# A change to a kernel

A Trainium2 kernel in raw Bass. Each change is traced through the code before it is run; then its result is given, and at the end why.

## The inputs

From the reference program:

~~~python
D_MODEL = 1024
BATCH = 1
SEQ = 1024
DEPTH = 2
N_META = 16
CONV_WIDTH = 4
NORM_EPS = 1e-6
RG_WIDTH = 2 * D_MODEL
RG_BLOCK = 256
RG_BLOCKS = RG_WIDTH // RG_BLOCK
RG_C = 8.0
DN_HEAD_DIM = 128
DN_QK_HEADS = D_MODEL // DN_HEAD_DIM
DN_V_HEADS = 2 * DN_QK_HEADS
DN_QK_WIDTH = DN_QK_HEADS * DN_HEAD_DIM
DN_V_WIDTH = DN_V_HEADS * DN_HEAD_DIM
DN_CONV_CH = 2 * DN_QK_WIDTH + DN_V_WIDTH
DN_PROJ = DN_CONV_CH + DN_V_WIDTH + 4 * DN_V_HEADS
CHUNK = 64
N_A_LAYERS = (DEPTH + 1) // 2
N_B_LAYERS = DEPTH // 2
kernel_name = "hybrid_rglru_gdn_meta_encoder"
_drawn_inputs = setup_inputs
def setup_inputs(seed: int = 0) -> dict:
    key = jax.random.key(seed)
    ks = jax.random.split(key, 16)
    nrm = jax.random.normal
    f32 = jnp.float32
    a0 = jax.random.uniform(ks[8], (N_A_LAYERS, 2, RG_WIDTH), f32, 0.9, 0.999)
    dt = jax.random.uniform(ks[13], (N_B_LAYERS, 2, DN_V_HEADS), f32, 0.001, 0.1)
    return {
        "x": nrm(ks[0], (BATCH, SEQ, D_MODEL), f32),
        "meta_tokens": nrm(ks[1], (N_META, D_MODEL), f32),
        "norm_w": 1.0 + 0.1 * nrm(ks[2], (DEPTH, 2, D_MODEL), f32),
        "rg_w_in": nrm(ks[3], (N_A_LAYERS, D_MODEL, 2 * RG_WIDTH), f32) * D_MODEL ** -0.5,
        "rg_conv_w": nrm(ks[4], (N_A_LAYERS, CONV_WIDTH, RG_WIDTH), f32) * CONV_WIDTH ** -0.5,
        "rg_conv_b": 0.01 * nrm(ks[5], (N_A_LAYERS, RG_WIDTH), f32),
        "rg_gate_w": nrm(ks[6], (N_A_LAYERS, 2, 2, RG_BLOCKS, RG_BLOCK, RG_BLOCK), f32) * RG_BLOCK ** -0.5,
        "rg_gate_b": 0.1 * nrm(ks[7], (N_A_LAYERS, 2, 2, RG_BLOCKS, RG_BLOCK), f32),
        "rg_lambda": jnp.log(a0) - jnp.log1p(-a0),
        "rg_w_out": nrm(ks[9], (N_A_LAYERS, RG_WIDTH, D_MODEL), f32) * RG_WIDTH ** -0.5,
        "dn_w_in": nrm(ks[10], (N_B_LAYERS, D_MODEL, DN_PROJ), f32) * D_MODEL ** -0.5,
        "dn_conv_w": nrm(ks[11], (N_B_LAYERS, CONV_WIDTH, DN_CONV_CH), f32) * CONV_WIDTH ** -0.5,
        "dn_a_log": jnp.log(jax.random.uniform(ks[12], (N_B_LAYERS, 2, DN_V_HEADS), f32, 1.0, 16.0)),
        "dn_dt_bias": jnp.log(jnp.expm1(dt)),
        "dn_norm_w": 1.0 + 0.1 * nrm(ks[14], (N_B_LAYERS, DN_HEAD_DIM), f32),
        "dn_w_out": nrm(ks[15], (N_B_LAYERS, DN_V_WIDTH, D_MODEL), f32) * DN_V_WIDTH ** -0.5,
    }
def setup_inputs(seed=0):
    import zlib
    import numpy as np
    out = dict(_drawn_inputs(seed))
    spreads = {}
    factors = {}
    for name, (base, spread) in spreads.items():
        noise = np.random.default_rng([zlib.crc32(name.encode()), seed]).standard_normal(out[name].shape)
        drawn = base * np.exp(spread * noise) if base else spread * noise
        out[name] = __import__('jax').numpy.asarray(drawn.astype(out[name].dtype))
    for name, factor in factors.items():
        out[name] = (out[name] * factor).astype(out[name].dtype)
    return out
~~~

## The kernel

This version passes the check below. Parts that the changes do not touch are left out, as marked.

~~~python
import math
from contextlib import ExitStack
import numpy as np
import concourse.bass as bass
from concourse import mybir
F32 = mybir.dt.float32
F32R = mybir.dt.float32r
ALU = mybir.AluOpType
ACT = mybir.ActivationFunctionType
P = 128
D = 1024
KT = D // P
SEQ, META = 1024, 16
T = SEQ + META
CH = 104
NC = T // CH
PIECES = [(0, 416), (416, 416), (832, 208)]
EVEN = [(0, 348), (348, 346), (694, 346)]
# ... lines 19 to 24 left out
V_HEADS = 16
EPS = 1e-6
LEVELS = 7
UNIT = KT * P
FIRST_COLUMNS = (W // 2, 0, W, W + P)
A_CONV, A_GATEB = 0, 64
B_NORM, B_CONVB, B_LAM, B_DNNORM = 0, 32, 48, 80
class Phase(ExitStack):
# ... lines 33 to 36 left out
    def semaphore(self, name):
        self.sems.append(self.enter_context(self.nc.semaphore(name)))
        return self.sems[-1]
    @property
    def passed(self):
        if not self._passed:
            self._passed.append(self.semaphore("passed"))
        return self._passed[0]
    def counter(self, name, per=0, start=1, ahead=0, given=0):
        self.counters.append(Sem(self.semaphore(name), per, start, ahead, given))
        return self.counters[-1]
# ... lines 48 to 59 left out
    def __exit__(self, *exc):
        self.programs.__exit__(*exc)
        if exc[0] is None:
            with self.nc.Block() as block:
                @block.gpsimd
                def _(e):
# ... lines 66 to 74 left out
    def __init__(self, sem, per=0, start=1, ahead=0, given=0):
        self.sem, self.per, self.start, self.ahead, self.given = sem, per, start, ahead, given
    def at(self, n, k):
        return n * self.per + (self.start + self.ahead + k)
def build(nc, x, meta_tokens, norm_w, rg_w_in, rg_conv_w, rg_conv_b, rg_gate_w, rg_gate_b, rg_lambda,
          rg_w_out, dn_w_in, dn_conv_w, dn_a_log, dn_dt_bias, dn_norm_w, dn_w_out, out):
    with ExitStack() as top:
        def sb(stack, name, shape, dt=F32, **side):
            return stack.enter_context(nc.sbuf_tensor(name, shape, dt, **side))
# ... lines 84 to 87 left out
        h_dram = nc.dram_tensor("h_scratch", (KT, P, T), F32, kind="Internal").ap()
# ... lines 89 to 95 left out
        ps = top.enter_context(nc.psum_tensor("ps", [P, 8, 512], F32))
        c = {
            "ident": sb(top, "ident", [P, P]),
            "ones": sb(top, "ones", [P, P]),
            "upto": sb(top, "upto", [CH, 2, CH]),
            "after": sb(top, "after", [CH, 2, CH]),
            "gram_mask": sb(top, "gram_mask", [CH, 2, 2, CH]),
            "level_mask": sb(top, "level_mask", [CH, LEVELS, 2, P], mybir.dt.bfloat16),
# ... lines 104 to 114 left out
        with ExitStack() as s:
            yhi, ylo = tiles(sb(s, "rg_yhi", [P, KT, T], F32R)), twin(s, "rg_ylo", [P, KT, T])
            o_raw, ylo = (tiles(v) for v in ylo)
            room = weight_room(sb, s, "rg")
# ... lines 119 to 128 stand in the diff
        placed = lambda name, shape, at, dt=F32: nc.alloc_sbuf_tensor_at(name, shape, dt, offset=at)
        out_y, out_ysum, out_sq = (placed("out_" + name, shape, base + 4 * T * at)
                        for name, shape, at in (("y", [P, KT, T], 0), ("ysum", [P, T], KT), ("asq", [P, T], KT + 1)))
        with ExitStack() as s2:
            tables = sb(s2, "tables", [P, 5, 2 * NC * 16])
            t = {name: tables[0:P if name == "gt" else CH, i, :].rearrange("p (d k h) -> p d k h", d=2, k=NC)
                 for i, name in enumerate(("gc", "beta", "eg", "tail", "gt"))}
# ... lines 136 to 138 left out
            with ExitStack() as s:
                room = weight_room(sb, s, "dn")
                yhi, ylo = (tiles(sb(s, name, [P, KT, T], F32R)) for name in ("dn_yhi", "dn_ylo"))
                cols = dn_w_in[0].rearrange("(k p) m -> p k m", p=P)
                with s3:
                    with ExitStack() as s4:
                        ab = {"raw": sb(s4, "ab_raw", [P, KT, 4 * V_HEADS]),
                              "hi": sb(s4, "ab_hi", [P, KT, 4 * V_HEADS], F32R),
                              "lo": sb(s4, "ab_lo", [P, KT, 4 * V_HEADS], F32R),
                              "w": cols[:, :, 3 * W:3 * W + 4 * V_HEADS]}
                        norms(nc, sb, ps, c, "n1", h_dram, y, ysum, 1, 2, yhi, ylo, ab=ab,
                              lead=(room, [cols[:, :, at:at + P] for at in FIRST_COLUMNS]))
                dn_project(nc, sb, ps, c, t, yhi, ylo, room, dn_w_in, (dn_dt_bias, dn_a_log), rows_dram, qk_dram,
                           krow_dram, vrow_dram, z_dram, nq_dram)
            dn_chunks(nc, sb, ps, c, t, qk_dram, krow_dram, vrow_dram, z_dram, nq_dram, rows_dram, o_dram, dn_w_out,
                      placed, base, out_y[:, :, :], out_ysum[:, :], out_sq[:, :])
        with ExitStack() as s:
# ... lines 156 to 167 stand in the diff
        row_in = [sem(f"row_in{i}") for i in range(ROWS)]
# ... lines 169 to 174 stand in the diff
            loads = [
                (prow[A_CONV:A_CONV + 64, 0, :], rg_conv_w.rearrange("a j (t p) -> (a j t) p", p=P)),
                (prow[A_GATEB:A_GATEB + 64, 0, :],
                 rg_gate_b.rearrange("a d g n (t p) -> (a d g n t) p", p=P)),
                (prow[B_NORM:B_NORM + 32, 1, :], norm_w.rearrange("a b (k p) -> (a b k) p", p=P)),
                (prow[B_CONVB:B_CONVB + 16, 1, :], rg_conv_b.rearrange("a (t p) -> (a t) p", p=P)),
                (prow[B_LAM:B_LAM + 32, 1, :], rg_lambda.rearrange("a d (t p) -> (a d t) p", p=P)),
                (prow[B_DNNORM:B_DNNORM + 1, 1, :], dn_norm_w),
                (prow[:, 2, :], dn_conv_w.rearrange("a j (t p) -> (a j t) p", p=P)),
            ]
            for dst, src in loads:
                e.dma_start(dst, src).then_inc(par_in, 16)
            for k in range(NC):
# ... lines 188 to 193 stand in the diff
                else:
                    e.dma_start(hrow[:, k % ROWS, :], x[0, k * CH - META:(k + 1) * CH - META, :]) \
                        .then_inc(row_in[k % ROWS], 16)
        @block.gpsimd
        def _(e):
            count = [0]
            def then(ins):
                count[0] += 1
                ins.then_inc(masks, 1)
                e.wait_ge(masks, count[0])
            def select(view, op, fill, base, ch, pattern):
                then(e.affine_select(out=view, in_=view, compare_op=op, fill=fill, base=base,
                                     pattern=pattern, channel_multiplier=ch))
            then(e.memset(c["ident"][:, :], 0.0))
            e.affine_select(out=c["ident"][:, :], in_=c["ident"][:, :], compare_op=ALU.not_equal,
                            fill=1.0, base=0, pattern=[[-1, P]], channel_multiplier=1) \
# ... lines 210 to 214 left out
            for m in ("upto", "after"):
                then(e.memset(c[m][:, :, :], 1.0))
            select(c["upto"][:, 0, :], ALU.is_ge, 0.0, 0, -1, [[1, CH]])
            select(c["upto"][:, 1, :], ALU.is_ge, 0.0, 0, 1, [[-1, CH]])
            select(c["after"][:, 0, :], ALU.is_gt, 0.0, 0, 1, [[-1, CH]])
            select(c["after"][:, 1, :], ALU.is_gt, 0.0, 0, -1, [[1, CH]])
            gm = c["gram_mask"]
            then(e.memset(gm[:, :, 0, :], -1.0))
            then(e.memset(gm[:, :, 1, :], 1.0))
            select(gm[:, 0, 0, :], ALU.is_gt, 0.0, 0, -1, [[1, CH]])
# ... lines 225 to 244 stand in the diff
            e.wait_ge(par_in, 16 * 7)
            for k, rows in enumerate((P, 81, P)):
                ins = e.transpose(ps[:, 6, k * P:k * P + rows], prow[0:rows, k, :],
                                  c["ident"][0:rows, 0:rows])
            ins.then_inc(par_t, 1)
            def row_sums(k):
                e.wait_ge(diag_done, k + 1)
                e.matmul(ps[:, 4 + k // CPB, (k % CPB) * CH:(k % CPB + 1) * CH], c["ones"][0:CH, :], diag[:, k % 2, :],
                         start=True, stop=True).then_inc(row_sum, 1)
            for k in range(NC):
                slot = k % 2
                e.wait_ge(row_in[k % ROWS], 16 * (k // ROWS + 1 + (k % ROWS == 0)))
                if k >= 2:
                    e.wait_ge(row_free, k - 1)
                for b in range(KT):
                    o = ps[:, 2 * slot + b // 4, (b % 4) * CH:(b % 4 + 1) * CH]
                    ins = e.transpose(o, hrow[:, k % ROWS, b * P:(b + 1) * P], c["ident"][0:CH, 0:CH])
                ins.then_inc(row_t, 1)
                if k == 0:
                    e.wait_ge(masks, 2)
                    e.wait_ge(par_done, 3)
                else:
                    row_sums(k - 1)
            row_sums(NC - 1)
        @block.vector
        def _(e):
            for k in range(NC):
# ... lines 272 to 275 left out
                    e.tensor_scalar(c["rg_neg_half_c"][:, :], work[:, 3, :], 4.0, None, ALU.mult) \
                        .then_inc(dve_done, 1)
                    e.wait_ge(dve_done, n + 1)
                e.wait_ge(row_t, k + 1)
# ... lines 280 to 285 stand in the diff
            def then(ins):
                n[0] += 1
                ins.then_inc(par_done, 1)
                e.wait_ge(par_done, n[0])
            e.wait_ge(par_t, 1)
            e.wait_ge(masks, 6)
            par = c["par"]
            then(e.activation(par[:, 0, :], ps[:, 6, 0:P], ACT.Copy))
            then(e.activation(par[:, 1, 0:81], ps[:, 6, P:P + 81], ACT.Copy))
            then(e.activation(par[:, 2, :], ps[:, 6, 2 * P:3 * P], ACT.Copy))
            e.activation(c["rg_half_gateb"][:, :], par[:, 0, A_GATEB:A_GATEB + 64], ACT.Copy, scale=0.5)
            e.activation(c["half_dn_norm"][:, :], par[:, 1, B_DNNORM:B_DNNORM + 1], ACT.Copy, scale=0.5)
            lam = par[:, 1, B_LAM:B_LAM + 32]
            e.activation(tmp[:, 0, :], lam, ACT.Abs).then_inc(act_done, 1)
            e.wait_ge(act_done, 1)
            e.activation(tmp[:, 1, :], tmp[:, 0, :], ACT.Exp, scale=-1.0).then_inc(act_done, 1)
# ... lines 302 to 314 stand in the diff
        n[0] += 1
        ins.then_inc(done, 1)
        e.wait_ge(done, n[0])
    z, z2, p = at(0), at(1), at(2)
    then(e.tensor_scalar(z2, expo, 2.0, None, ALU.add))
    then(e.reciprocal(p, z2))
    then(e.tensor_tensor(z, expo, p, ALU.mult))
    then(e.tensor_tensor(z2, z, z, ALU.mult))
# ... lines 323 to 328 left out
def norms(nc, sb, ps, c, tag, h_dram, yt, ysum, post, pre, yhi, ylo, out=None, h=None, ab=None, first=None,
          lead=None):
    par = c["par"]
    with Phase(nc) as s:
        ht = sb(s, tag + "_h", [P, KT, T]) if h is None else h
# ... lines 334 to 337 left out
        ROWS = 4
        orow = sb(s, tag + "_orow", [CH, ROWS, D]) if out is not None else None
        groups = ((0, NC),) if out is None else ((0, NC // 2), (NC // 2, NC))
        sem = lambda n: s.semaphore(tag + n)
        h_in = [sem(f"h_in{k}") for k in range(KT)]
        squared, summed, ln_done, rn_done = sem("squared"), sem("summed"), sem("ln"), sem("rn")
        added, scaled, stored, hi_done, lo_done = (sem(x) for x in ("added", "scaled", "stored", "hi", "lo"))
        term = sem("term")
        w_in, w_hi, w_lo = [sem("w_in0"), sem("w_in1")], sem("w_hi"), sem("w_lo")
        w_next = sem("w_next")
        ab_in, ab_hi, ab_lo = (sem(x) for x in ("ab_in", "ab_hi", "ab_lo"))
        turned, row_done, out_done = sem("turned"), sem("row_done"), [sem(f"out{b}") for b in range(ROWS)]
        block = s.block()
# ... lines 351 to 359 stand in the diff
                e.dma_start(ab["raw"][:, :, :], ab["w"]).then_inc(ab_in, 16)
                for j in range(2):
                    e.dma_start(lead[0][0][:, j, :].rearrange("p (k m) -> p k m", k=KT), lead[1][j]) \
                        .then_inc(w_in[j], 16)
            for k in range(KT) if yt is not None else ():
                e.dma_start(ht[:, k, :], h_dram[k]).then_inc(h_in[k], 16)
            if yt is None:
                e.wait_ge(stored, 16 * KT)
            elif pre is not None:
                for k in range(KT):
                    e.wait_ge(added, k + 1)
                    e.dma_start(h_dram[k], ht[:, k, :]).then_inc(stored, 16)
                for j in range(2, 4):
                    e.wait_ge(w_lo, j - 1)
# ... lines 374 to 377 left out
            if out is not None:
                for k in range(NC):
                    e.wait_ge(row_done, k + 1)
                    if k == 0:
                        e.dma_start(out[0, 0:CH - META, :], orow[META:CH, 0, :]).then_inc(out_done[0], 16)
                    else:
                        e.dma_start(out[0, k * CH - META:(k + 1) * CH - META, :], orow[:, k % ROWS, :]) \
                            .then_inc(out_done[k % ROWS], 16)
                for b in range(ROWS):
                    e.wait_ge(out_done[b], 16 * len(range(b, NC, ROWS)))
        @block.scalar
        def _(e):
            for r, src in enumerate(rounds):
                for k in range(KT) if src is ht and not first else ():
# ... lines 392 to 395 left out
                    e.activation(sq[:, k % 2, :], src[:, k, :], ACT.Square).then_inc(squared, 1)
                if not first:
                    e.wait_ge(summed, r + KT if src is ht else 1)
                for src_, dst in halves(ps, 4 if first else 3 * r, rn[:, r % RN, :]):
                    e.activation(dst, src_, ACT.Ln, scale=1.0 / D, bias=c["eps"][:, 0:1]).then_inc(ln_done, 1)
                e.wait_ge(ln_done, 2 * (r + 1))
                e.activation(rn[:, r % RN, :], rn[:, r % RN, :], ACT.Exp, scale=-0.5).then_inc(rn_done, 1)
                if src is ht:
                    for k in range(KT):
                        e.wait_ge(scaled, k + 1)
                        e.activation(yhi[k], tmp[:, k % TMP, :], ACT.Copy).then_inc(hi_done, 1)
            if out is not None:
                for k in range(NC):
                    e.wait_ge(turned, k + 1)
                    if k >= ROWS:
                        e.wait_ge(out_done[k % ROWS], 16 * (k // ROWS))
                    e.activation(orow[:, k % ROWS, :].rearrange("p (a n) -> p a n", a=2),
                                 ps[0:CH, 4 + 2 * (k % 2):6 + 2 * (k % 2), :], ACT.Copy).then_inc(row_done, 1)
        @block.tensor
        def _(e):
            for r, src in enumerate(rounds):
                n = KT if src is ht else 1
                for k in range(n) if not first else ():
                    if src is ht:
                        e.wait_ge(squared, k + 1)
                    for i, (t0, tn) in enumerate(PIECES):
                        ins = e.matmul(ps[:, 3 * r + i, 0:tn], c["ones"][:, :],
# ... lines 423 to 428 stand in the diff
                e.wait_ge(w_lo, 1)
                e.wait_ge(ln_done, 4)
                for k in range(KT):
                    e.wait_ge(lo_done, k + 1)
                    for b, (t0, tn) in AB_PIECES:
                        o = ps[0:4 * V_HEADS, b, 0:tn]
                        e.matmul(o, ab["hi"][:, k, :], yhi[k][:, t0:t0 + tn], start=(k == 0), stop=False)
                        e.matmul(o, ab["hi"][:, k, :], ylo[k][:, t0:t0 + tn], start=False, stop=False)
                        e.matmul(o, ab["lo"][:, k, :], yhi[k][:, t0:t0 + tn], start=False, stop=(k == KT - 1))
                    cols = slice(k * P, (k + 1) * P)
# ... lines 439 to 453 left out
        def _(e):
            for r, src in enumerate(rounds):
                e.wait_ge(rn_done, r + 1)
                w = lambda j, k: par[:, 1, B_NORM + j * KT + k:B_NORM + j * KT + k + 1]
                if src is yt:
                    for i, (c0, c1) in enumerate(groups):
                        v = slice(c0 * CH, c1 * CH)
                        for k in range(KT):
# ... lines 462 to 465 left out
                            e.tensor_tensor(ht[:, k, v], ht[:, k, v], yt[:, k, v], ALU.add).then_inc(added, 1)
                else:
                    for k in range(KT + 1):
                        if k < KT:
                            if k >= TMP:
                                e.wait_ge(lo_done, k - TMP + 1)
                            e.scalar_tensor_tensor(tmp[:, k % TMP, :], ht[:, k, :], w(pre, k), rn[:, r % RN, :],
                                                   ALU.mult, ALU.mult).then_inc(scaled, 1)
                        if k:
                            e.wait_ge(hi_done, k)
                            e.tensor_tensor(ylo[k - 1], tmp[:, (k - 1) % TMP, :], yhi[k - 1], ALU.subtract) \
                                .then_inc(lo_done, 1)
        @block.gpsimd
        def _(e):
            if ab:
                e.wait_ge(ab_in, 16)
                e.tensor_copy(ab["hi"][:, :, :], ab["raw"][:, :, :]).then_inc(ab_hi, 1)
# ... lines 483 to 490 stand in the diff
                e.tensor_tensor(lo[:, j, :], raw[:, j, :], hi[:, j, :], ALU.subtract).then_inc(w_lo, 1)
def hold(e, passed):
    e.sem_inc(passed, 1)
def weight_room(sb, stack, tag, **side):
    return (sb(stack, tag + "_raw", [P, 2, UNIT], **side), sb(stack, tag + "_whi", [P, 2, UNIT], F32R, **side),
            sb(stack, tag + "_wlo", [P, 2, UNIT], F32R, **side))
class Weights:
    def __init__(self, nc, sb, s, tag, parts, act_units=0, ahead=0, room=None, come=0, given=None):
# ... lines 499 to 501 left out
        self.raw, self.hi, self.lo = room or weight_room(sb, s, tag)
# ... lines 503 to 507 left out
    def load(self, e, n, j, *pairs, gone=0):
        e.wait_ge(self.split.sem, self.split.at(n, j - 1 - gone))
        hold(e, self.passed)
        for view, src in pairs:
            e.dma_start(view(self.raw[:, j % 2, :]), src).then_inc(self.loaded[j % 2].sem, 16)
# ... lines 513 to 517 left out
    def split_unit(self, e, n, j, tile, used, hi_by_act=None, nth=None, gone=0):
# ... lines 519 to 522 left out
        else:
            before = 2 if j >= 4 and self.hi_done.per < len(self.parts) else 0
            hold(e, self.passed)
            e.tensor_copy(self.hi[:, slot, :], self.raw[:, slot, :]).then_inc(self.hi_done.sem, 1)
# ... lines 527 to 529 left out
    def hi_unit(self, e, n, j, tile, used, done, gone=0):
        self.wait_unit(e, n, j, tile, used, gone)
        e.activation(self.hi[:, j % 2, :], self.raw[:, j % 2, :], ACT.Copy).then_inc(done.sem, 1)
def project(e, ps, bank, wt, blocks, moving, first=True, last=True):
    end = len(blocks) - 1
    for k, ((slot, col), (mhi, mlo)) in enumerate(zip(blocks, moving)):
        whi, wlo = wt.hi[:, slot, col:col + P], wt.lo[:, slot, col:col + P]
        for i, (t0, tn) in enumerate(EVEN):
# ... lines 538 to 548 left out
def conv_taps(e, acc, xpad, weight, sem, n, base, these=(1, 2, 3)):
    for j in these:
        e.scalar_tensor_tensor(acc, xpad[:, j:j + T], weight(j), acc, ALU.mult, ALU.add) \
            .then_inc(sem.sem, 1)
        e.wait_ge(sem.sem, sem.at(n, base + j))
def rg_loop(nc, sb, ps, c, yhi, ylo, room, w_in, gate_w, o_dram, w_out, y, ysum, twin, o_raw):
    with Phase(nc) as s:
# ... lines 556 to 561 left out
        first_raw, o0 = twin(s, "o_first", [P, 2, T])
        both = lambda m: (m[:, 0, 0:T], m[:, 1, 0:T])
        o_rows = [both(o0), both(o1), both(o2), both(xhi), both(xlo), *zip(yhi, ylo), both(o13[:, 1]),
                  both(o13[:, 0]), both(o15)]
# ... lines 566 to 572 stand in the diff
        xhi_done, xlo_done = S("xhi", 2), S("xlo", 2)
        z_tanh, z_out = S("z_tanh", 4), S("z_out", 4, 3)
        gate_out = S("gate_out", 16)
        th_done, a_done, asq_done = S("th", 4), S("a", 4), S("asq", 4)
        v_done, u_done, s_done, b_done = S("v", 4), S("u", 4), S("s", 4), S("b", 4)
        scan, osum, odone = S("scan", 4, 3), S("osum", 2), S("odone", 2)
        o_out = [S("o_out0", 16, 16), S("o_out1", 16, 16)]
        wo = Weights(nc, sb, s, "rgo", (1, 1, 1, 1), room=room, given=0)
        o_in = [s.semaphore(f"rgo_o_in{k}") for k in range(WT - 2)]
        hi_done, lo_dve, lo_pool = (s.semaphore("rgo_" + name) for name in ("ohi", "olo_dve", "olo_pool"))
# ... lines 583 to 592 left out
        X0, X1, G0, G1, Z0, Z1 = range(6)
        @block.sync
        def _(e):
            cols = w_in[0].rearrange("(k p) m -> p k m", p=P)
# ... lines 597 to 602 left out
            def columns(n, j, at, gone=0):
                wt.load(e, n, j, (lambda r: r.rearrange("p (k m) -> p k m", k=KT),
                                  cols[:, :, bass.ds(at, P)]), gone=gone)
# ... lines 606 to 651 left out
        def _(e):
            e.memset(xpad[:, :, 0:1], 0.0)
            e.memset(xpad[:, :, T + 1:T + 4], 0.0).then_inc(pad_done.sem, 1)
            def x_unit(n, t):
                e.wait_ge(xtile.sem, xtile.at(n, t + 1))
# ... lines 657 to 662 left out
            def last_gates(i):
                wt.wait_unit(e, LAST, G0 + i, tile, i - 1, 2)
                e.tensor_copy(wt.hi[:, i, :], wt.raw[:, i, :]).then_inc(gate_hi.sem, 1)
# ... lines 666 to 681 left out
            def out_low(k):
                e.wait_ge(hi_done, k + 1)
                e.tensor_tensor(o_rows[k][1], o_src[k], o_rows[k][0], ALU.subtract).then_inc(lo_pool, 1)
# ... lines 685 to 694 left out
            out_low(5), out_low(6), out_low(7)
            wo.split_unit(e, 0, 2, step, 1)
            out_low(8), out_low(9), out_low(10)
            wo.split_unit(e, 0, 3, step, 2)
# ... lines 699 to 704 stand in the diff
            conv = [(xhi[:, i, :], xlo[:, i, :]) for i in range(2)]
            def columns(n, j, done, gone=0):
                e.wait_ge(wt.split.sem, wt.split.at(n, j + 1 - gone))
                project(e, ps, 3 * (j % 2), wt, [(j % 2, k * P) for k in range(KT)], rows).then_inc(done.sem, 1)
# ... lines 709 to 738 left out
            def first_pair():
                for j in range(4):
# ... lines 741 to 749 left out
                                ins.then_inc(half.sem, 1)
                    else:
                        for i in range(OPU):
                            row_ready(OPU * j + i)
# ... lines 754 to 760 stand in the diff
            first_pair()
            with e.Fori(1, KT // 2) as n:
                for j in range(4):
                    e.wait_ge(wo.split.sem, wo.split.at(n, j + 1))
# ... lines 765 to 775 left out
        def _(e):
# ... lines 777 to 780 left out
            def x_copy(n, t):
                e.wait_ge(xtile.sem, xtile.at(n, t + 1))
                e.wait_ge(taps.sem, taps.at(n, 0))
                for src, dst in even_parts(ps, 3 * t, xpad[:, t, 1:T + 1]):
                    e.activation(dst, src, ACT.Copy).then_inc(x_out.sem, 1)
            def first_taps(n):
                e.wait_ge(tap0.sem, tap0.at(n, 0))
                for col, src in enumerate((par[:, 0, A_CONV:A_CONV + 16], par[:, 1, B_CONVB:B_CONVB + 16])):
                    e.activation(xpar[:, :, col:col + 1], pick(n, src, 1), ACT.Copy).then_inc(xpar_done.sem, 1)
# ... lines 790 to 796 left out
            def high(n, t):
                e.wait_ge(taps.sem, taps.at(n, 3 * t + 3))
                e.activation(xhi[:, t, :], xc[:, t, :], ACT.Copy).then_inc(xhi_done.sem, 1)
            def out_high(k):
# ... lines 801 to 804 left out
                e.activation(o_rows[k][0], o_src[k], ACT.Copy).then_inc(hi_done, 1)
            def turn(n, last):
                gone = 2 if last else 0
                def z(t):
                    e.wait_ge(tile.sem, tile.at(n, 9 + t))
                    e.wait_ge(odone.sem, odone.at(n, 0))
                    for src, dst in even_parts(ps, 3 * t, zs[:, t, :]):
                        e.activation(dst, src, ACT.Tanh, scale=0.5).then_inc(z_tanh.sem, 1)
                def decay(i):
# ... lines 814 to 821 left out
                    e.activation(asq[:, :], a[:, d, t, :], ACT.Square).then_inc(asq_done.sem, 1)
# ... lines 823 to 825 left out
                for src, k in ((c["rg_half_c"][:, :], 2), (c["rg_neg_half_c"][:, :], 2),
                               (c["rg_half_gateb"][:, :], 4)):
                    e.activation(gpar[:, :, col:col + k], pick(n, src, k), ACT.Copy).then_inc(gpar_done.sem, 1)
# ... lines 829 to 873 left out
            with e.Fori(0, KT // 2) as n:
                row = lambda t: y[:, bass.ds(n * 2 + t, 1), :].rearrange("p a t -> p (a t)")
                for t in range(2):
# ... lines 877 to 880 left out
                    for src, dst in even_parts(ps, 3 * t, row(t)):
                        hold(e, s.passed)
                        e.activation(dst, src, ACT.Copy).then_inc(y_out.sem, 1)
                for t in range(2):
# ... lines 885 to 887 left out
                    e.activation(asq[:, :], row(t), ACT.Square).then_inc(squared.sem, 1)
        @block.vector
        def _(e):
# ... lines 891 to 950 left out
            def out_low(k):
                e.wait_ge(hi_done, k + 1)
                e.tensor_tensor(o_rows[k][1], o_src[k], o_rows[k][0], ALU.subtract).then_inc(lo_dve, 1)
# ... lines 954 to 967 left out
def dn_project(nc, sb, ps, c, t, yhi, ylo, room, w_in, row_consts, rows_dram, qk_dram, krow_dram, vrow_dram, z_dram,
               nq_dram):
    AB, HD = 4 * V_HEADS, 2 * V_HEADS
    with Phase(nc) as s:
# ... lines 972 to 984 left out
        raw = sq[0:CH].rearrange("p a t -> p (a t)").rearrange("p (k q i) -> p k q i", k=NC, q=2)
# ... lines 986 to 998 left out
        sem = lambda n: s.semaphore("ab_" + n)
        consts_in, rows_out, ab_t, act, dve = (sem(n) for n in ("consts_in", "rows_out", "ab_t", "act", "dve"))
        sp, gdone, swap_done, swapped, g_exp = (sem(n) for n in ("sp", "g", "swap_done", "swapped", "g_exp"))
        sums_done, tabs, row_t, row_out, stored = (sem(n) for n in ("sums", "tabs", "row_t", "row_out", "stored"))
        turned_d = lambda v, dd: v[:, slice(None) if dd == 0 else slice(None, None, -1),
                                   dd * V_HEADS:(dd + 1) * V_HEADS]
        S = lambda name, per=0, start=1: s.counter("dp_" + name, per, start)
# ... lines 1006 to 1027 left out
        def _(e):
            cols = w_in[0].rearrange("(k p) m -> p k m", p=P)
# ... lines 1030 to 1046 left out
            def store_rows(n, dram, rows, groups, done):
                e.wait_ge(row_done.sem, row_done.at(n, groups))
                hold(e, s.passed)
                e.dma_start(dram.rearrange("n c x -> c n x")[:, bass.ds(n, 1), :], rows).then_inc(done.sem, 16)
# ... lines 1051 to 1063 left out
            def store_tables():
                for i, (src, done) in enumerate(((rows[:, 0:T], 3), (rows[:, T:2 * T], 5))):
                    e.wait_ge(row_out, done)
# ... lines 1067 to 1097 left out
            for done in (*qk_out, *z_st, *nq_out, krow_out, vrow_out):
                e.wait_ge(done.sem, done.at(QK_HEADS, 0))
        @block.gpsimd
        def _(e):
# ... lines 1102 to 1126 left out
        def _(e):
# ... lines 1128 to 1135 left out
            def sums(n, i, rest):
# ... lines 1137 to 1144 left out
                for bank, q in ((6, 2),) if rest else ((6, 0), (7, 1)):
                    t0, tn = PIECES[q]
# ... lines 1147 to 1182 left out
            def running_sums():
                e.wait_ge(gdone, 1)
                for dd in range(2):
                    g, cols = g_tok[:, dd, :, :], slice(dd * NC * V_HEADS, (dd + 1) * NC * V_HEADS)
# ... lines 1187 to 1199 left out
            def rows_by_heads(r):
                if r == 0:
                    e.wait_ge(tabs, 9)
                for b in range(2) if r < 2 else (0,):
# ... lines 1204 to 1209 left out
                    ins.then_inc(row_t, 1)
# ... lines 1211 to 1266 left out
        def _(e):
            e.wait_ge(pad_done.sem, pad_done.at(0, 1))
            def turn(n, first=False):
                def copy_in(j):
                    e.wait_ge(tile.sem, tile.at(n, j + 1))
                    e.wait_ge(taps.sem, taps.at(n, 3 * (j - 1)))
                    for src, dst in even_parts(ps, 3 * (j % 2), xpad[:, j % 2, 1:T + 1]):
                        e.activation(dst, src, ACT.Copy).then_inc(x_out.sem, 1)
# ... lines 1275 to 1284 left out
                def tanh(j):
                    e.wait_ge(taps.sem, taps.at(n, 3 * j + 3))
                    e.wait_ge(silu.sem, silu.at(n, j - 1))
                    e.activation(tht[:, j % 2, :], dsts[j], ACT.Tanh, scale=0.5).then_inc(th_done.sem, 1)
                def square(i):
# ... lines 1290 to 1293 left out
                    e.activation(sq[:, i, :], qk[:, i, :], ACT.Square, scale=0.5).then_inc(sq_done.sem, 1)
# ... lines 1295 to 1312 left out
                def z(i):
                    e.wait_ge(tile.sem, tile.at(n, i + 5))
                    e.wait_ge(z_st[i].sem, z_st[i].at(n, 0))
                    for src, dst in even_parts(ps, 3 * i, zs[:, i, :]):
                        e.activation(dst, src, ACT.Tanh, scale=0.5).then_inc(z_tanh.sem, 1)
                def keys_out(q):
# ... lines 1319 to 1322 left out
                    e.activation(krow[:, k0:k1, :].rearrange("p a m -> p (a m)"),
                                 ps[0:CH, 6 + q % 2, 0:(k1 - k0) * P], ACT.Copy).then_inc(row_done.sem, 1)
                def values_out(q):
# ... lines 1326 to 1328 left out
                    e.activation(vrow[:, 2 * q:2 * q + 2, :, :].rearrange("p a b m -> p (a b m)"),
                                 ps[0:CH, q % 3, :], ACT.Copy, scale=0.25).then_inc(row_done.sem, 1)
                def products_out(*chunks):
                    for k in chunks:
                        e.wait_ge(gram.sem, gram.at(n, k + 1))
                        e.activation(raw[:, k].rearrange("p q i -> p (q i)"), ps[0:CH, 7 - k % 2, 0:2 * CH],
                                     ACT.Copy).then_inc(raw_done.sem, 1)
# ... lines 1336 to 1406 left out
        def _(e):
            conv_w = par[:, 2, :].rearrange("p (j t) -> p j t", t=32)
            def columns(n):
                e.wait_ge(nt_done.sem, nt_done.at(n, 0))
                e.tensor_copy(gcol[:, :, :, :], t["gc"][:, :, :, bass.ds(n * 2, 2)]).then_inc(cols_done.sem, 1)
                e.tensor_copy(bcol[:, :, :, :], t["beta"][:, :, :, bass.ds(n * 2, 2)]).then_inc(cols_done.sem, 1)
# ... lines 1413 to 1420 left out
                e.scalar_tensor_tensor(swap, c["ident"][0:CH, 0:CH], -2.0, swap, ALU.mult, ALU.add) \
# ... lines 1422 to 1548 left out
def dn_chunks(nc, sb, ps, c, tabs, qk_dram, krow_dram, vrow_dram, z_dram, nq_dram, rows_dram, o_dram,
# ... lines 1550 to 1558 left out
    with Phase(nc) as s:
# ... lines 1560 to 1594 left out
        S = lambda name, per=0, start=1: s.counter("dn_" + name, per, start)
# ... lines 1596 to 1609 left out
        hi_done, lo_done = s.semaphore("dno_ohi"), s.semaphore("dno_olo")
# ... lines 1611 to 1628 left out
        def period(p, steps, pre, inverse, state, finish, final, extra=lambda *_: None):
            lo, hi = steps
# ... lines 1631 to 1662 left out
        def _(e):
# ... lines 1664 to 1758 left out
        def _(e):
# ... lines 1760 to 1823 left out
        def _(e):
# ... lines 1825 to 1970 left out
        def _(e):
            def make(n):
# ... lines 1973 to 1980 left out
                def state(g, piece):
                    i = par_of(g)
                    if piece == 1:
                        e.wait_ge(vm.sem, vm.at(n, g + 1))
                        for m in range(4):
                            ins = e.activation(vn[:, m, :], ps[0:CH, 7, m * P:(m + 1) * P], ACT.Copy,
                                               scale=head["beta"][:, i, m // 2, g % NC, m % 2:m % 2 + 1])
# ... lines 1988 to 2048 left out
        def _(e):
# ... lines 2050 to 2176 left out
~~~

## The check

Each version is built for the chip and then run in the instruction-level simulator with its race detector on. The run must end, and the outputs must be finite and agree with the reference within bounds. A version can fail by a data race, a semaphore race, a deadlock, NaN or inf, wrong values, a read of memory that it has not written, or a refusal by the build. The simulator fills memory that was never written with NaN and refuses most reads of bytes that still belong to an earlier tile.

## Change 1, to the kernel above

~~~diff
--- before.py
+++ after.py
@@ -119,10 +119,9 @@
             with ExitStack() as s2:
                 h = sb(s2, "h_first", [P, KT, T])
                 setup(nc, sb, ps, c, x, meta_tokens, norm_w, rg_conv_w, rg_conv_b, rg_gate_b, rg_lambda,
-                      dn_conv_w, dn_norm_w, h)
-                norms(nc, sb, ps, c, "n0", h_dram, None, None, 0, 0, yhi, ylo, h=h,
-                      first=(room, [rg_w_in[0].rearrange("(k p) m -> p k m", p=P)[:, :, j * P:(j + 1) * P]
-                                    for j in (0, 1)]))
+                      dn_conv_w, dn_norm_w, h,
+                      (room, [rg_w_in[0].rearrange("(k p) m -> p k m", p=P)[:, :, j * P:(j + 1) * P] for j in (0, 1)]))
+                norms(nc, sb, ps, c, "n0", h_dram, None, None, 0, 0, yhi, ylo, h=h, first=room)
             rg_loop(nc, sb, ps, c, yhi, ylo, room, rg_w_in, rg_gate_w, o_dram, rg_w_out, y, ysum, twin,
                     o_raw)
         base = (nc.sbuf_base + 31) // 32 * 32
@@ -156,12 +155,12 @@
             sb(s, "out_held", [P, KT + 2, T])
             norms(nc, sb, ps, c, "n2", h_dram, out_y[:, :, :], out_ysum[:, :], 3, None, None, None, out)
 def setup(nc, sb, ps, c, x, meta_tokens, norm_w, rg_conv_w, rg_conv_b, rg_gate_b, rg_lambda,
-          dn_conv_w, dn_norm_w, ht):
+          dn_conv_w, dn_norm_w, ht, first):
     with Phase(nc) as s:
         prow = sb(s, "prow", [P, 3, P])
-        ROWS = 4
+        ROWS = 7
         hrow = sb(s, "hrow", [CH, ROWS, D])
-        junk, ssq, diag = sb(s, "row_sq", [CH, D]), sb(s, "row_ssq", [CH, NC]), sb(s, "row_diag", [CH, 2, CH])
+        junk, ssq, diag = sb(s, "row_sq", [CH, 2, D]), sb(s, "row_ssq", [CH, NC]), sb(s, "row_diag", [CH, 2, CH])
         tmp, work = sb(s, "sp_tmp", [P, 4, 32]), sb(s, "sp_work", [P, 4, 32])
         sem = lambda n: s.semaphore(n)
         par_in, masks, par_t, par_done = sem("par_in"), sem("masks"), sem("par_t"), sem("par_done")
@@ -169,6 +168,7 @@
         ident_ready, row_t, row_free = sem("ident_ready"), sem("row_t"), sem("row_free")
         row_sq, diag_done, row_sum = sem("row_sq"), sem("row_diag"), sem("row_sum")
         act_done, dve_done = sem("sp_act"), sem("sp_dve")
+        w_in, w_hi, w_lo = [sem("w_in0"), sem("w_in1")], sem("w_hi"), sem("w_lo")
         block = s.block()
         @block.sync
         def _(e):
@@ -188,6 +188,10 @@
                 if k >= ROWS:
                     e.wait_ge(row_t, k - ROWS + 1)
                     e.wait_ge(row_sq, k - ROWS + 1)
+                if k == 6:
+                    for j in range(2):
+                        e.dma_start(first[0][0][:, j, :].rearrange("p (k m) -> p k m", k=KT), first[1][j]) \
+                            .then_inc(w_in[j], 16)
                 if k == 0:
                     e.dma_start(hrow[0:META, 0, :], meta_tokens).then_inc(row_in[0], 16)
                     e.dma_start(hrow[META:CH, 0, :], x[0, 0:CH - META, :]).then_inc(row_in[0], 16)
@@ -225,20 +229,12 @@
             select(gm[:, 1, 0, :], ALU.is_gt, 0.0, 0, 1, [[-1, CH]])
             select(gm[:, 0, 1, :], ALU.is_ge, 0.0, 0, -1, [[1, CH]])
             select(gm[:, 1, 1, :], ALU.is_ge, 0.0, 0, 1, [[-1, CH]])
-            lm = c["level_mask"]
-            then(e.memset(lm[:, :, :, :], 0.0))
-            for l in range(LEVELS):
-                m = 1 << l
-                nb = P // (2 * m)
-                v = [lm[:, l, d, :].rearrange("p (b h j) -> p b h j", h=2, j=m)[:, :, d, :] for d in (0, 1)]
-                for d in (0, 1):
-                    then(e.memset(v[d], 1.0))
-                select(v[0], ALU.is_ge, 0.0, -m, 1, [[-2 * m, nb], [0, m]])
-                select(v[0], ALU.is_ge, 0.0, 2 * m - 1, -1, [[2 * m, nb], [0, m]])
-                select(v[1], ALU.is_ge, 0.0, 0, 1, [[-2 * m, nb], [0, m]])
-                select(v[1], ALU.is_ge, 0.0, m - 1, -1, [[2 * m, nb], [0, m]])
-                for d in (0, 1):
-                    select(lm[:, l, d, :], ALU.not_equal, 1.0, 0, 1, [[-1, P]])
+            raw, hi, lo = first[0]
+            for j in range(2):
+                e.wait_ge(w_in[j], 16)
+                e.tensor_copy(hi[:, j, :], raw[:, j, :]).then_inc(w_hi, 1)
+                e.wait_ge(w_hi, j + 1)
+                e.tensor_tensor(lo[:, j, :], raw[:, j, :], hi[:, j, :], ALU.subtract).then_inc(w_lo, 1)
         @block.tensor
         def _(e):
             e.wait_ge(ident_ready, 1)
@@ -280,6 +276,11 @@
                 src = ps[:, 2 * (k % 2):2 * (k % 2) + 2, 0:4 * CH].rearrange("p a (b t) -> p a b t", t=CH)
                 dst = ht[:, :, k * CH:(k + 1) * CH].rearrange("p (a b) t -> p a b t", b=4)
                 e.tensor_copy(dst, src).then_inc(row_free, 1)
+                e.wait_ge(row_sq, k + 1)
+                if k >= 2:
+                    e.wait_ge(row_sum, k - 1)
+                e.tensor_scalar(diag[:, k % 2, :], c["ident"][0:CH, 0:CH], ssq[:, k:k + 1], None, ALU.mult) \
+                    .then_inc(diag_done, 1)
         @block.scalar
         def _(e):
             n = [0]
@@ -302,13 +303,32 @@
             e.activation(tmp[:, 2, :], lam, ACT.Relu, scale=-1.0).then_inc(act_done, 1)
             for k in range(NC):
                 e.wait_ge(row_in[k % ROWS], 16 * (k // ROWS + 1 + (k % ROWS == 0)))
-                e.activation(junk[:, :], hrow[:, k % ROWS, :], ACT.Square, accum_out=ssq[:, k:k + 1]) \
+                if k >= 2:
+                    e.wait_ge(row_sq, k - 1)
+                e.activation(junk[:, k % 2, :], hrow[:, k % ROWS, :], ACT.Square, accum_out=ssq[:, k:k + 1]) \
                     .then_inc(row_sq, 1)
-                e.wait_ge(row_sq, k + 1)
-                if k >= 2:
-                    e.wait_ge(row_sum, k - 1)
-                e.activation(diag[:, k % 2, :], c["ident"][0:CH, 0:CH], ACT.Copy, scale=ssq[:, k:k + 1]) \
-                    .then_inc(diag_done, 1)
+def level_masks(e, lm, done):
+    count = [0]
+    def then(ins):
+        count[0] += 1
+        ins.then_inc(done, 1)
+        e.wait_ge(done, count[0])
+    def select(view, op, fill, base, ch, pattern):
+        then(e.affine_select(out=view, in_=view, compare_op=op, fill=fill, base=base,
+                             pattern=pattern, channel_multiplier=ch))
+    then(e.memset(lm[:, :, :, :], 0.0))
+    for l in range(LEVELS):
+        m = 1 << l
+        nb = P // (2 * m)
+        v = [lm[:, l, d, :].rearrange("p (b h j) -> p b h j", h=2, j=m)[:, :, d, :] for d in (0, 1)]
+        for d in (0, 1):
+            then(e.memset(v[d], 1.0))
+        select(v[0], ALU.is_ge, 0.0, -m, 1, [[-2 * m, nb], [0, m]])
+        select(v[0], ALU.is_ge, 0.0, 2 * m - 1, -1, [[2 * m, nb], [0, m]])
+        select(v[1], ALU.is_ge, 0.0, 0, 1, [[-2 * m, nb], [0, m]])
+        select(v[1], ALU.is_ge, 0.0, m - 1, -1, [[2 * m, nb], [0, m]])
+        for d in (0, 1):
+            select(lm[:, l, d, :], ALU.not_equal, 1.0, 0, 1, [[-1, P]])
 def softplus(e, work, expo, relu, at, done):
     n = [0]
     def then(ins):
@@ -351,9 +371,6 @@
         rounds = ([yt] if yt is not None else []) + ([ht] if pre is not None else [])
         @block.sync
         def _(e):
-            for j in range(2) if first else ():
-                e.dma_start(first[0][0][:, j, :].rearrange("p (k m) -> p k m", k=KT), first[1][j]) \
-                    .then_inc(w_in[j], 16)
             for k in range(KT) if yt is None else ():
                 e.dma_start(h_dram[k], ht[:, k, :]).then_inc(stored, 16)
             if ab:
@@ -423,6 +440,15 @@
                                        sq[:, k % 2, t0:t0 + tn] if src is ht else ysum[:, t0:t0 + tn],
                                        start=(k == 0), stop=(k == n - 1))
                     ins.then_inc(summed, 1)
+            for k in range(KT) if first else ():
+                e.wait_ge(lo_done, k + 1)
+                for j in range(2):
+                    _, whi, wlo = first
+                    for b, (t0, tn) in enumerate(EVEN):
+                        o, cols = ps[:, 3 * j + b, 0:tn], slice(k * P, (k + 1) * P)
+                        e.matmul(o, whi[:, j, cols], yhi[k][:, t0:t0 + tn], start=(k == 0), stop=False)
+                        e.matmul(o, whi[:, j, cols], ylo[k][:, t0:t0 + tn], start=False, stop=False)
+                        e.matmul(o, wlo[:, j, cols], yhi[k][:, t0:t0 + tn], start=False, stop=(k == KT - 1))
             if ab:
                 _, whi, wlo = lead[0]
                 e.wait_ge(ab_lo, 1)
@@ -483,8 +509,8 @@
                 e.wait_ge(ab_hi, 1)
                 e.tensor_tensor(ab["lo"][:, :, :], ab["raw"][:, :, :], ab["hi"][:, :, :], ALU.subtract) \
                     .then_inc(ab_lo, 1)
-            for j in range(2) if first or lead else ():
-                raw, hi, lo = (first or lead)[0]
+            for j in range(2) if lead else ():
+                raw, hi, lo = lead[0]
                 e.wait_ge(w_in[j], 16)
                 e.tensor_copy(hi[:, j, :], raw[:, j, :]).then_inc(w_hi, 1)
                 e.wait_ge(w_hi, j + 1)
@@ -566,7 +592,8 @@
         o_src = [m[:, 1, 0:T] for m in (first_raw, xpad, xc, xhi_raw, xlo_raw)] + o_raw + [v[:, 1, 1], a[:, 0, 0], a[:, 0, 1]]
         xpar, gpar, dpar = sb(s, "xpar", [P, 2, 2]), sb(s, "gpar", [P, 2, 8]), sb(s, "dpar", [P, 3, 2])
         S = lambda name, per=0, start=1: s.counter("rg_" + name, per, start)
-        xtile, tile = S("xtile", 2), S("tile", 10, 3)
+        xtile, tile = s.counter("rg_xtile", 2, 1, 0, 2), S("tile", 10, 3)
+        masks = s.semaphore("rg_masks")
         gate_hi = S("gate_hi", 2)
         xpar_done, gpar_done, dpar_done, pad_done = S("xpar", 2), S("gpar", 3), S("dpar", 1), S("pad")
         x_out, tap0, taps = S("x_out", 4), S("tap0", 2), S("taps", 6)
@@ -699,6 +726,7 @@
             with e.Fori(1, KT // 2) as n:
                 for j in range(4):
                     wo.split_unit(e, n, j, step, j - 1)
+            level_masks(e, c["level_mask"], masks)
         @block.tensor
         def _(e):
             rows = [(yhi[k], ylo[k]) for k in range(KT)]
@@ -754,7 +782,6 @@
                             for t in range(2):
                                 ins = out_product(j, i, t)
                     ins.then_inc(step.sem, 1)
-            columns(0, X0 - 2, xtile), columns(0, X1 - 2, xtile)
             with e.Fori(0, LAST) as n:
                 turn(n, False)
             turn(LAST, True)
~~~

### Trace

1. Hunks in order.
   - `build`: weight sources go to `setup`; `norms` "n0" gets `first=room`.
   - `setup`: `ROWS` 4 to 7, `junk` doubled, semaphores `w_in`, `w_hi`, `w_lo` added, two weight DMAs at `k == 6`.
   - Setup GpSimd: level masks removed, weight split added. `diag` moves from scalar to vector.
   - New function `level_masks`.
   - `norms`: sync DMAs and GpSimd split removed for `first`, and tensor products into banks 0 to 5 added.
   - `rg_loop`: `xtile` gets given 2, `masks` is new, `level_masks` ends the GpSimd program, and two `columns` calls are removed.

2. Row ring. Is the wait value still right with seven slots? Slot 0 gets two DMAs for k=0, so its wait is 16*(0+1+1)=32. Row 7 reuses slot 0 and waits 16*(1+1+1)=48. Row 8 in slot 1 waits 32, and row 9 in slot 2 waits 32. Before row 7 the sync engine waits `row_t >= 1` and `row_sq >= 1`, the two readers of row 0. Row 9 waits for 3 of each. Each slot has its own semaphore with at most one outstanding stage, and slot 0's pair is waited to 32 by both readers. This agrees with the Trainium skill's DMA page, which asks for one semaphore per slot in flight.

3. `junk` and `ssq`. Square k writes `junk[:, k % 2, :]` after `row_sq >= k - 1`. For k=2 that is 1, so square 0 is complete; for k=9 it is 8, so square 7 is complete. `ssq` columns are distinct. The waits cover every overwrite.

4. `diag` on vector. What orders its three operands?
   - `ssq[:, k:k+1]` follows `e.wait_ge(row_sq, k + 1)`, and the increment sits on the Square itself.
   - `ident` was ready before the tensor engine's transposes, and the vector loop has already passed `row_t >= k + 1`.
   - Slot k%2 was last read by `row_sums(k - 2)`, and `row_sum >= k - 1` covers it.

   All operands are fp32 in SBUF and start at partition 0, and the output has CH partitions. The scalar is a legal `[P, 1]` pointer.

5. Can the new vector wait close a cycle? Tensor trip 0 transposes row 0 and waits for `par_done` 3, which scalar reaches before its row loop. Trip 1 transposes row 1, then `row_sums(0)` waits for `diag_done` 1. Vector trip 0 needs `row_t` 1 and `row_sq` 1 only. Trip 2 needs `row_free` 1, then `row_sums(1)` needs `diag_done` 2. Vector trip 2 needs `row_t` 3 and `row_sum` 1, and both precede `row_sums(1)` on the tensor queue. Trip 9 needs `row_sum` 8, from `row_sums(7)`, issued in trip 8. The final `row_sums(9)` needs `diag_done` 10. The scalar row loop depends on DMA and itself; rows 7 and up also need `row_t` 1 to 3, already reachable. No cycle appears. The softplus wait in the left-out vector lines is fed by scalar activations placed before its row loop.

6. PSUM in setup. Transposes use banks 0 to 3, alternating pairs under `row_free`. Row sums use bank 4 upward, and parameter transposes use bank 6 with readers finished by `par_done` 3. Moving `diag` takes no PSUM access with it.

7. Weight split. The two DMAs fill `raw[:, 0]` and `raw[:, 1]` with separate semaphores. GpSimd waits `w_in[j] >= 16`, copies to `hi`, waits `w_hi >= j + 1`, then subtracts. No earlier tile owner or reader of `room` exists in setup. `ident_ready` and the masks counted by scalar come before this code in the GpSimd program, so they do not depend on the DMAs.

8. Who writes `whi` and `wlo` before the norm products? The setup split does, in the previous Phase. The block boundary orders phases, just as `ht`, the PSUM row sums and constants cross it. The removed n0 `w_lo` producer has no remaining n0 waiter: its printed waits sit under `ab` or the `lead` branch.

9. Norm products against Ln. Row sums occupy banks 4 onward and Ln reads from bank 4, while the new matmuls write 3*j+b, banks 0 to 5. Does a product reach bank 4 while Ln reads it? Product k=0 waits `lo_done >= 1`. That low part follows `hi_done`, `scaled` and `rn_done`; the Exp behind `rn_done` follows `ln_done >= 2`. Both Ln reads are finished. The PSUM page's collision rule is met by that chain.

10. Product values. k=0 starts each bank, and k=7 stops it with the low-weight product. The six groups have six separate banks, so one `first_mm` cannot clear another group's bits. Widths 348, 346, 346 total 1040 and fit 512 each. `lo_done` k+1 implies `yhi[k]` and `ylo[k]` are complete. The terms hi·hi, hi·lo and lo·hi match the three-term pattern of the `ab` products.

11. Handoff to `rg_loop`. The removed calls had j=-2 and -1, giving banks 3*(j%2) = 0 and 3. The new j=0 and 1 also give 0 and 3, and `x_copy` reads 3*t. `xtile.at(0,1)=2` and `at(0,2)=3`; start 1 plus given 2 is 3, the value the removed increments left. The initializer using `given` is left out; the field already exists for counters. The removed `wt.split` waits guarded reads that now finish one Phase earlier. `tile` was never incremented by these calls.

12. Level masks. The sequence has 1+7*8=57 self-counted instructions on a fresh semaphore, each followed by its wait. No printed consumer is in `rg_loop`; the mask is persistent in `c` and the Phase ends before the delta-net phases. Shapes and predicates are copied unchanged; m=64 gives nb=1 as before.

13. Space in setup, per partition. Stacked: y 33280, ysum 4160, yhi 33280, ylo 33280, room 24576, h 33280, in all 161856. Setup locals: 1536+28672+8192+40+832+512+512=40296. Sum 202152 of about 212,800, leaving about 10,700. The printed masks and identities take 512+512+832+832+1664+3584=7936. The inferable rest of `c` (par 1536, half gate biases 256, three small tables about 260, others of a few bytes) reaches about 10 KB. Several hundred bytes remain by this estimate, but the allocations of y, ysum and the rest are in left-out lines, so no overflow follows. This is the tight place.

14. Forecast: the ordering and counts close. The riskiest new access is the product into banks 4 and 5 over the row sums, closed by `e.wait_ge(lo_done, k + 1)`. The remaining doubt is the unprinted space total and the meaning of `given`. A pass is expected.

Verdict before the run: it passes the check (chance of passing: 82 in 100).

### Result

The version passed the check.

## Why change 1 passed

A near version was refused by the build:

~~~text
AssertionError: ran out of SBUF while allocating tensor hrow (dt.float32[104, 10, 1024]); need 40960B, have 39328B (base=152576, top=191904)
  line 2195, in kernel: build(nc, *args)
  line 121, in build: setup(nc, sb, ps, c, x, meta_tokens, norm_w, rg_conv_w, rg_conv_b, rg_gate_b, rg_lambda,
  line 161, in setup: hrow = sb(s, "hrow", [CH, NC, D])
  line 83, in sb: return stack.enter_context(nc.sbuf_tensor(name, shape, dt, **side))
~~~

From that version to this one:

~~~diff
--- before.py
+++ after.py
@@ -159,10 +159,11 @@
     with Phase(nc) as s:
         prow = sb(s, "prow", [P, 3, P])
-        hrow = sb(s, "hrow", [CH, NC, D])
-        junk, ssq, diag = sb(s, "row_sq", [CH, D]), sb(s, "row_ssq", [CH, NC]), sb(s, "row_diag", [CH, 2, CH])
+        ROWS = 7
+        hrow = sb(s, "hrow", [CH, ROWS, D])
+        junk, ssq, diag = sb(s, "row_sq", [CH, 2, D]), sb(s, "row_ssq", [CH, NC]), sb(s, "row_diag", [CH, 2, CH])
         tmp, work = sb(s, "sp_tmp", [P, 4, 32]), sb(s, "sp_work", [P, 4, 32])
         sem = lambda n: s.semaphore(n)
         par_in, masks, par_t, par_done = sem("par_in"), sem("masks"), sem("par_t"), sem("par_done")
-        row_in = [sem(f"row_in{i}") for i in range(NC)]
+        row_in = [sem(f"row_in{i}") for i in range(ROWS)]
         ident_ready, row_t, row_free = sem("ident_ready"), sem("row_t"), sem("row_free")
         row_sq, diag_done, row_sum = sem("row_sq"), sem("row_diag"), sem("row_sum")
@@ -185,4 +186,7 @@
                 e.dma_start(dst, src).then_inc(par_in, 16)
             for k in range(NC):
+                if k >= ROWS:
+                    e.wait_ge(row_t, k - ROWS + 1)
+                    e.wait_ge(row_sq, k - ROWS + 1)
                 if k == 6:
                     for j in range(2):
@@ -193,6 +197,6 @@
                     e.dma_start(hrow[META:CH, 0, :], x[0, 0:CH - META, :]).then_inc(row_in[0], 16)
                 else:
-                    e.dma_start(hrow[:, k, :], x[0, k * CH - META:(k + 1) * CH - META, :]) \
-                        .then_inc(row_in[k], 16)
+                    e.dma_start(hrow[:, k % ROWS, :], x[0, k * CH - META:(k + 1) * CH - META, :]) \
+                        .then_inc(row_in[k % ROWS], 16)
         @block.gpsimd
         def _(e):
@@ -246,10 +250,10 @@
             for k in range(NC):
                 slot = k % 2
-                e.wait_ge(row_in[k], 32 if k == 0 else 16)
+                e.wait_ge(row_in[k % ROWS], 16 * (k // ROWS + 1 + (k % ROWS == 0)))
                 if k >= 2:
                     e.wait_ge(row_free, k - 1)
                 for b in range(KT):
                     o = ps[:, 2 * slot + b // 4, (b % 4) * CH:(b % 4 + 1) * CH]
-                    ins = e.transpose(o, hrow[:, k, b * P:(b + 1) * P], c["ident"][0:CH, 0:CH])
+                    ins = e.transpose(o, hrow[:, k % ROWS, b * P:(b + 1) * P], c["ident"][0:CH, 0:CH])
                 ins.then_inc(row_t, 1)
                 if k == 0:
@@ -299,6 +303,8 @@
             e.activation(tmp[:, 2, :], lam, ACT.Relu, scale=-1.0).then_inc(act_done, 1)
             for k in range(NC):
-                e.wait_ge(row_in[k], 32 if k == 0 else 16)
-                e.activation(junk[:, :], hrow[:, k, :], ACT.Square, accum_out=ssq[:, k:k + 1]) \
+                e.wait_ge(row_in[k % ROWS], 16 * (k // ROWS + 1 + (k % ROWS == 0)))
+                if k >= 2:
+                    e.wait_ge(row_sq, k - 1)
+                e.activation(junk[:, k % 2, :], hrow[:, k % ROWS, :], ACT.Square, accum_out=ssq[:, k:k + 1]) \
                     .then_inc(row_sq, 1)
 def level_masks(e, lm, done):
~~~

The tightest place is space in `setup`, where this change adds three `hrow` rows and a second `junk` buffer. In the near version `hrow` had `NC` = 10 rows. That is 10*1024*4 = 40960 bytes per partition, and the message reports 39328 free (191904 - 152576) with `prow` already allocated.

`ROWS = 7` takes 28672 and leaves 10656. The later tensors take 8192 + 40 + 832 + 512 + 512 = 10088, so 568 bytes remain before any padding. Eight rows with this `junk` would leave 6560 and not fit (not run). The deciding rule is the message's: a tensor must fit between base and top.

Seven slots make rows 7, 8 and 9 reuse slots 0, 1 and 2. Before each reload, `e.wait_ge(row_t, k - ROWS + 1)` and the matching `row_sq` wait hold the DMA until both readers are done. The readers wait `16 * (k // ROWS + 1 + (k % ROWS == 0))`, which is 48 for row 7 and 32 for rows 8 and 9, the full counts. The DMA page's rule that only the full count means landed data is kept.

The near version stopped in the build, so its message shows nothing about these waits or about `junk`. Their soundness rests on the code and on this version's pass in the simulator.

On a chip. No chip run of this version is shown, and a pass in the simulator leaves that open.

The trace in hindsight. The forecast was right. Step 13 decided the space: its 40296 bytes of setup locals, less the 1536 of `prow`, is 38760, which fits the 39328 reported free and leaves 568, in line with "Several hundred bytes remain". Step 2 settled the ring reuse, and steps 3 to 5 the overwrites and the new vector waits. Step 13 estimated the rest of `c` and took `y` and `ysum` from left-out allocations; the near message now fixes the remaining room without them. Step 11 rested on left-out lines for how `given` sets the counter, and step 5 for the softplus wait; the pass supports both in the simulator.

To carry over. When a ring of rows is lengthened beside resident tensors, add up every tensor allocated after it as well as the ring itself. Then check that each reused slot's reload waits for all its readers and that each reader waits for the full count of its round.
